# A change to a kernel

A Trainium2 kernel in Tile for eight cores. Each change is traced through the code before it is run; then its result is given, and at the end why.

## The inputs

From the reference program:

~~~python
D_MODEL = 1024
BATCH = 1
SEQ = 256
DEPTH = 2
HEAD_DIM = 64
MOBA_HEADS = 4
MOBA_BLOCK = 256
MOBA_TOPK = 3
SWA_Q_HEADS = 4
SWA_KV_HEADS = 2
SWA_WINDOW = 128
DIFF_HEADS = 4
DIFF_V_DIM = 2 * HEAD_DIM
A_Q = MOBA_HEADS * HEAD_DIM
B_Q = SWA_Q_HEADS * HEAD_DIM
B_KV = SWA_KV_HEADS * HEAD_DIM
C_QK = DIFF_HEADS * 2 * HEAD_DIM
C_V = DIFF_HEADS * DIFF_V_DIM
N_BRANCH = 3
SPLIT_SIZES = (A_Q, A_Q, A_Q, B_Q, B_KV, B_KV, C_QK, C_QK, C_V, N_BRANCH * D_MODEL)
IN_COLS = A_Q * 3 + B_Q + 2 * B_KV + 2 * C_QK + C_V + N_BRANCH * D_MODEL
D_FF = 2816
FFN_HALF = 0.5
ROPE_THETA = 10000.0
Q_BLOCK = 128
EPS = 1e-6
NEG = -1e30
kernel_name = "hybrid_moba_swa_diff_macaron"
_drawn_inputs = setup_float32
def setup_float32(seed: int = 0) -> dict:
    key = jax.random.key(0)
    ks = jax.random.split(key, 32)
    L, D, F, dh = DEPTH, D_MODEL, D_FF, HEAD_DIM
    def w(k, shape, fan_in):
        return jax.random.normal(k, shape, jnp.float32) * fan_in ** -0.5
    def gain(k, shape):
        return 1.0 + 0.02 * jax.random.normal(k, shape, jnp.float32)
    def small(k, shape, sc):
        return sc * jax.random.normal(k, shape, jnp.float32)
    return {
        "x": jax.random.normal(ks[0], (BATCH, SEQ, D), jnp.float32),
        "ffn1_norm": gain(ks[1], (L, D)),
        "ffn1_w_gate": w(ks[2], (L, D, F), D),
        "ffn1_w_up": w(ks[3], (L, D, F), D),
        "ffn1_w_down": w(ks[4], (L, F, D), F),
        "mix_norm": gain(ks[5], (L, D)),
        "w_in": w(ks[6], (L, D, IN_COLS), D),
        "moba_q_norm": gain(ks[7], (L, dh)),
        "moba_k_norm": gain(ks[8], (L, dh)),
        "swa_q_norm": gain(ks[9], (L, dh)),
        "swa_k_norm": gain(ks[10], (L, dh)),
        "swa_sinks": small(ks[11], (L, SWA_Q_HEADS), 0.5),
        "diff_q_norm": gain(ks[12], (L, dh)),
        "diff_k_norm": gain(ks[13], (L, dh)),
        "diff_lambda_q1": small(ks[14], (L, dh), 0.1),
        "diff_lambda_k1": small(ks[15], (L, dh), 0.1),
        "diff_lambda_q2": small(ks[16], (L, dh), 0.1),
        "diff_lambda_k2": small(ks[17], (L, dh), 0.1),
        "diff_subln": gain(ks[18], (L, DIFF_V_DIM)),
        "w_branch_a": w(ks[19], (L, A_Q, D), A_Q),
        "w_branch_b": w(ks[20], (L, B_Q, D), B_Q),
        "w_branch_c": w(ks[21], (L, C_V, D), C_V),
        "w_out": w(ks[22], (L, D, D), D),
        "ffn2_norm": gain(ks[23], (L, D)),
        "ffn2_w_gate": w(ks[24], (L, D, F), D),
        "ffn2_w_up": w(ks[25], (L, D, F), D),
        "ffn2_w_down": w(ks[26], (L, F, D), F),
    }
def setup_float32(seed=0):
    import zlib
    import numpy as np
    out = dict(_drawn_inputs(seed))
    spreads = {}
    factors = {'ffn1_norm': 3.959,
     'moba_q_norm': 8.0,
     'moba_k_norm': 8.0,
     'swa_q_norm': 8.0,
     'swa_k_norm': 8.0,
     'swa_sinks': 200.0,
     'diff_q_norm': 5.961,
     'diff_k_norm': 5.378,
     'diff_subln': 14.348,
     'ffn2_norm': 5.393}
    for name, (base, spread) in spreads.items():
        noise = np.random.default_rng([zlib.crc32(name.encode()), seed]).standard_normal(out[name].shape)
        drawn = base * np.exp(spread * noise) if base else spread * noise
        out[name] = __import__('jax').numpy.asarray(drawn.astype(out[name].dtype))
    for name, factor in factors.items():
        out[name] = (out[name] * factor).astype(out[name].dtype)
    return out
def setup_inputs():
    return {k: jnp.asarray(v).astype(jnp.bfloat16) for k, v in setup_float32(0).items()}
~~~

## The kernel

This version passes the check below. Parts that the changes do not touch are left out, as marked.

~~~python
import math
import numpy as np
from concourse import mybir
import concourse.bass as bass
A = mybir.ActivationFunctionType
OP = mybir.AluOpType
AX = mybir.AxisListType
F32, F16, BF, I32 = mybir.dt.float32, mybir.dt.float16, mybir.dt.bfloat16, mybir.dt.int32
G = [list(range(8))]
CORES = ("core_a", "core_b", "hbm")
MAGIC = 1597463007.0
def input_shard_spec():
    s = {}
    for f in ("ffn1", "ffn2"):
        s[f + "_w_gate"] = (None, None, CORES)
        s[f + "_w_up"] = (None, None, CORES)
        s[f + "_w_down"] = (None, CORES, None)
    for b in "abc":
        s["w_branch_" + b] = (None, None, CORES)
    s["w_out"] = (None, CORES, None)
    return s
def _constants():
# ... lines 23 to 36 left out
    for c in range(8):
# ... lines 38 to 46 left out
        for h in range(2):
            qa = h * 128 + q
            ok = (k <= qa) & ((qa - k < 128) if swa else True)
            mask[c, :, h, 0] = np.where(ok, 0.0, -1e30)
            qc = h * 128 + par * 64 + (q % 64)
            mask[c, :, h, 1] = np.where(k <= qc, 0.0, -1e30)
    return uni, per, mask.reshape(8, 128, 1024)
class Step:
    def __init__(self, eng, cost, deps, fn, lat, t0):
        self.eng, self.cost, self.fn, self.lat, self.t0 = eng, cost, fn, lat, t0
        self.deps = [d for d in deps if d is not None]
        self.users = []
        self.half = 0
class Order:
    def __init__(self):
        self.steps = []
    def add(self, eng, cost, deps, fn, lat=0.14, t0=0.0):
        s = Step(eng, cost, deps, fn, lat, t0)
        for d in s.deps:
            d.users.append(s)
        s.n = len(self.steps)
        self.steps.append(s)
        return s
    def place(self, prio):
        left = [len(s.deps) for s in self.steps]
        at = [s.t0 for s in self.steps]
        ready = {s for s in self.steps if not s.deps}
        free, seq = {}, []
        while ready:
            first = min(max(at[s.n], free.get(s.eng, 0.0)) for s in ready)
            s = max((s for s in ready if max(at[s.n], free.get(s.eng, 0.0)) <= first + 1e-9),
                    key=lambda s: (-at[s.n] if s.eng == "DMA" else prio[s.n]))
            end = first + s.cost
            free[s.eng] = end
            seq.append((first, s))
            ready.remove(s)
            for u in s.users:
                left[u.n] -= 1
                at[u.n] = max(at[u.n], end + s.lat)
                if left[u.n] == 0:
                    ready.add(u)
        assert len(seq) == len(self.steps)
        return max(t + s.cost for t, s in seq), seq
    def emit(self, tries):
        rank = np.zeros(len(self.steps))
        for s in reversed(self.steps):
            rank[s.n] = s.cost + s.lat + max([rank[u.n] for u in s.users], default=0.0)
        half = np.array([s.half for s in self.steps], dtype=float)
        rng = np.random.RandomState(0)
        best = None
        for b in (0.0, 4.0, -4.0, 10.0, -10.0, 30.0, -30.0):
            r = self.place(rank + b * half)
            if best is None or r[0] < best[0]:
                best, prio = r, rank + b * half
        for i in range(tries):
            p = prio + rng.randn(len(rank)) * (rng.rand(len(rank)) < 0.05) * 8.0
            r = self.place(p)
            if r[0] <= best[0]:
                best, prio = r, p
        for t, s in best[1]:
            s.start = t
            s.fn()
        return best[0]
def kernel(tc, ins, outs):
    nc = tc.nc
    out = outs[0]
    V, S, GP, PE, SY = nc.vector, nc.scalar, nc.gpsimd, nc.tensor, nc.sync
    uni_np, per_np, mask_np = _constants()
    uni_d = nc.inline_tensor(uni_np, name="c_uni")
    per_d = nc.inline_tensor(per_np, name="c_per")
    idb_d = nc.inline_tensor(np.eye(128).astype(mybir.dt.np(BF)), name="c_idb")
    mask_d = nc.inline_tensor(mask_np.astype(mybir.dt.np(BF)), name="c_mask")
    pid = SY.partition_id()
    S.preload_act_table_set("natural_log_exp_and_others")
    x = ins["x"]
    pool = tc.sbuf_pool(name="w", bufs=1)
    w1 = tc.sbuf_pool(name="w1", bufs=1)
    psum = tc.psum_pool(name="ps", bufs=1)
    with pool as pool, w1 as w1, psum as psum:
        def bank(n):
            return psum.tile([128, 512], F32, name="bank" + n, tag="bank" + n)
        def st(shape, dt, name):
            return pool.tile(shape, dt, name=name)
        idb = st([128, 128], BF, "idb")
        uni = st([128, 384], F32, "uni")
        per = st([128, 80], F32, "per")
        xo = st([32, 1024], BF, "xo")
        grow = st([50, 128], BF, "grow")
        S.dma_start(out=idb[:], in_=idb_d[:, :])
        for h in range(2):
            SY.dma_start(out=xo[h * 16:(h + 1) * 16, :], in_=x[0, bass.ds(pid * 16 + h * 128, 16), :])
        for i, n in enumerate(["ffn1_norm", "mix_norm", "ffn2_norm"]):
            S.dma_start(out=grow[i * 16:(i + 1) * 16, :], in_=ins[n][:, :].rearrange("l (c p) -> (l c) p", p=128))
        S.dma_start(out=grow[48:50, :], in_=ins["diff_subln"][:, :])
        W = [dict(), dict()]
        issued = []
        FLY = 3
        od = Order()
        pieces = {}
        def wload(out, in_, key, kb, fly=FLY):
            d = SY.dma_start(out=out, in_=in_)
            n = len(issued)
            if n >= fly:
                tc.add_manual_dep(d.ins, issued[-fly][0].ins.name,
                                  mybir.DependencyInfo(mybir.DependencyClass.Sync, mybir.DependencyReason.DATA),
                                  reason="weight loads in flight")
            s = od.add("DMA", kb * 0.388 if kb > 0 else -kb * 0.728, [issued[-fly][1]] if n >= fly else [], lambda: None,
                       lat=1.6, t0=3.0 + 0.4 * n)
            issued.append((d, s))
            pieces.setdefault(key, []).append(s)
        def load_ffn(l, f):
            w = W[l][f] = dict(
                g=st([128, 8, 384], BF, f"wg{l}{f}"),
                u=st([128, 8, 384], BF, f"wu{l}{f}"),
                d=st([128, 3, 1024], BF, f"wd{l}{f}"),
            )
            gd = ins[f + "_w_gate"][l].rearrange("(c p) n -> p c n", p=128)
            ud = ins[f + "_w_up"][l].rearrange("(c p) n -> p c n", p=128)
            dd = ins[f + "_w_down"][l]
            GP.memset(w["g"][:, :, 352:384], 0.0)
            GP.memset(w["u"][:, :, 352:384], 0.0)
            for m, src in (("g", gd), ("u", ud)):
                for a in (0, 4):
# ... lines 170 to 173 left out
        def load_mix(l):
            w = W[l]
            w["qkv"] = st([128, 8, 576], BF, f"wqkv{l}")
            w["gate"] = st([128, 8, 3, 128], BF, f"wgate{l}")
            w["bab"] = st([64, 8, 128], BF, f"wbab{l}")
            w["bc"] = st([128, 4, 128], BF, f"wbc{l}")
            w["out"] = st([128, 1024], BF, f"wo{l}")
            wi = ins["w_in"][l].rearrange("(c p) n -> p c n", p=128)
            hd = pid // 2
# ... lines 183 to 220 left out
        ones = st([128, 128], BF, "ones")
# ... lines 222 to 227 left out
        S.activation(out=gT[:], in_=gps[:, 0:50], func=A.Copy)
# ... lines 229 to 238 left out
        gsub = st([128, 2], F32, "gsub")
        CG, SG, coef, sinkc = {}, {}, [], []
        def small_tables():
            V.tensor_copy(out=idt[:], in_=idb[:])
            for l in range(2):
                V.tensor_scalar(out=gsub[:, l:l + 1], in0=gT[:, 48 + l:49 + l], scalar1=0.2 + 0.6 * math.exp(-0.3 * l), scalar2=None, op0=OP.mult)
            V.tensor_copy(out=sel16[:], in_=per[:, 0:64])
        def rope_tables(l):
            sflag, mflag = per[:, 64:65], per[:, 65:66]
            g6 = w1.tile([128, 6, 64], F32, name=f"g6_{l}", tag="g6")
            for d, s in ((0, 4), (1, 4), (2, 5), (3, 5)):
                GP.tensor_copy(out=g6[:, d], in_=gb[:, s, l])
            g6t = w1.tile([128, 2, 64], F32, name=f"g6t{l}", tag="g6t")
            for d, m, s in ((4, 0, 2), (5, 1, 3)):
                GP.tensor_scalar(out=g6[:, d], in0=gb[:, s, l], scalar1=sflag, scalar2=None, op0=OP.mult)
                GP.tensor_scalar(out=g6t[:, d - 4], in0=gb[:, m, l], scalar1=mflag, scalar2=None, op0=OP.mult)
            GP.tensor_tensor(out=g6[:, 4:6], in0=g6[:, 4:6], in1=g6t[:], op=OP.add)
            for h in range(2):
                cg = CG[l, h] = st([128, 6, 2, 32], F16 if l else F32, f"cg{l}{h}")
                sg = SG[l, h] = st([128, 6, 2, 32], F16 if l else F32, f"sg{l}{h}")
                cos = uni[:, 128 + h * 64:128 + h * 64 + 32]
                sin = (uni[:, 320 + h * 32:352 + h * 32], uni[:, 128 + h * 64 + 32:128 + h * 64 + 64])
                g4 = g6[:].rearrange("p g (a d) -> p g a d", a=2)
                for a in range(2):
                    GP.tensor_tensor(out=cg[:, :, a], in0=g4[:, :, a], in1=cos.unsqueeze(1).to_broadcast([128, 6, 32]), op=OP.mult)
                    GP.tensor_tensor(out=sg[:, :, a], in0=g4[:, :, 1 - a], in1=sin[a].unsqueeze(1).to_broadcast([128, 6, 32]), op=OP.mult)
        def scalars(l):
            li = 0.8 - 0.6 * math.exp(-0.3 * l)
            lp = w1.tile([128, 2, 64], F32, name=f"lp{l}", tag="lp")
            ls = st([128, 2], F32, f"ls{l}")
            for i in range(2):
                V.tensor_tensor(out=lp[:, i], in0=lb[:, 2 * i, l], in1=lb[:, 2 * i + 1, l], op=OP.mult)
            V.tensor_reduce(out=ls[:], in_=lp[:], axis=AX.X, op=OP.add)
            S.activation(out=ls[:], in_=ls[:], func=A.Exp)
            cf = st([128, 1], F32, f"cf{l}")
            V.scalar_tensor_tensor(out=cf[:], in0=ls[:, 0:1], scalar=li, in1=ls[:, 1:2], op0=OP.add, op1=OP.subtract)
            V.scalar_tensor_tensor(out=cf[:], in0=cf[:], scalar=per[:, 67:68], in1=per[:, 66:67], op0=OP.mult, op1=OP.add)
            coef.append(cf)
            s4 = st([128, 4], F32, f"s4{l}")
            sv = st([128, 1], F32, f"sv{l}")
            sb = st([128, 1], BF, f"sb{l}")
            V.tensor_tensor(out=s4[:], in0=sk[:, l], in1=per[:, 68:72], op=OP.mult)
            V.tensor_reduce(out=sv[:], in_=s4[:], axis=AX.X, op=OP.add)
            V.tensor_scalar(out=sb[:], in0=sv[:], scalar1=8.0, scalar2=per[:, 72:73], op0=OP.mult, op1=OP.add)
            sinkc.append(sb)
        PEe, AC, DV, PO = "PE", "ACT", "DVE", "POOL"
        def act(n):
            return 0.095 + 0.00083 * n
        def dve(n):
            return 0.065 + 0.00104 * n
        class Half:
            def __init__(self, h):
                self.h = h
                self.readers = {b: [] for b in "ABCD"}
                self.x = []
                self.T = {}
            def add(self, eng, cost, deps, fn, lat=0.14, t0=0.0):
                s = od.add(eng, cost, deps, fn, lat, t0)
                s.half = self.h
                return s
            def bank(self, b):
                return bank(f"{self.h}{b}")
            def tile(self, shape, dt, name, tag=None):
                return w1.tile(shape, dt, name=f"{name}_{self.h}", tag=f"{tag or name}_{self.h}")
        def gather(H, sends, dst_shapes, dts):
            h = H.h
            dsts = [w1.tile([s[0], 8, s[1]], dt, name=f"ag{i}_{h}", tag=f"ag{i}_{h}") for i, (s, dt) in enumerate(zip(dst_shapes, dts))]
            with tc.collective(replica_groups=G, shared_outs=[d[:] for d in dsts], sems=1, stream=f"s{h}") as cc:
                (recv,) = cc.sems
                inc = 0
                for d, s in zip(dsts, sends):
                    inc += cc.remote_dma_broadcast_einops(d[:], s, remote_sem=recv, repeat="R p f -> S p R f")
                cc.wait_inc(recv, inc, acquire=[d[:] for d in dsts])
            return dsts
        def alltoall(H, send, F, dt):
            dst = w1.tile([128, 8, F], dt, name=f"aa{H.h}", tag=f"aa{H.h}")
            with tc.collective(replica_groups=G, shared_outs=[dst[:]], sems=1, stream=f"s{H.h}") as cc:
                (recv,) = cc.sems
                inc = cc.remote_dma_broadcast_einops(dst[:], send, remote_sem=recv, rearrange="R p S f -> S p R f")
                cc.wait_inc(recv, inc, acquire=[dst[:]])
            return dst
        def exchange(H, size, deps, fn):
            p = H.add(PO, 0.3, deps, fn, lat=0.3)
            return H.add("DMA", size, [p], lambda: None, lat=0.45)
        def add_rsqrt(H, src, shape, scale, tag, dep, key):
            n = int(np.prod(shape[1:]))
            def ln():
                y = H.T[key] = H.tile(shape, F32, "ry" + tag)
                S.activation(out=y[:], in_=src(), func=A.Ln, scale=scale, bias=eps[:])
            def ex():
                y = H.T[key]
                S.activation(out=y[:], in_=y[:], func=A.Exp, scale=-0.5)
            a = H.add(AC, act(n), [dep], ln)
            return a, H.add(AC, act(n), [a], ex)
        def add_norm(H, l, ni, hl, tmaj):
            h, T = H.h, H.T
            def sq():
                t = T["sq"] = H.tile([128, 8, 16], BF, "sq")
                S.activation(out=t[:], in_=xT[h][:], func=A.Square)
            def xg():
                t = T["xg"] = H.tile([128, 8, 16], F32, "xg")
                gcol = gT[:, ni * 16 + l * 8: ni * 16 + l * 8 + 8]
                V.tensor_tensor(out=t[:], in0=xT[h][:], in1=gcol.unsqueeze(2).to_broadcast([128, 8, 16]), op=OP.mult)
            def ss():
                sp = T["sp"] = H.bank("B")
                for c in range(8):
                    PE.matmul(sp[:, 0:16], lhsT=ones[:], rhs=T["sq"][:, c, :], start=(c == 0), stop=(c == 7))
            a = H.add(AC, act(128), H.x, sq, t0=5.0 + 0.7 * h)
            b = H.add(DV, dve(128), H.x, xg, t0=5.0 + 0.7 * h)
            c = H.add(PEe, 0.25, [a] + H.readers["B"], ss)
            d, e = add_rsqrt(H, lambda: T["sp"][:, 0:16], [128, 16], 1.0 / 1024, "n", c, "rn")
            H.readers["B"] = [d]
            shp = [128, 16, 8] if tmaj else [128, 8, 16]
            ct = (lambda t: t[:].rearrange("p t c -> p c t")) if tmaj else (lambda t: t[:])
            def scale():
                rb = T["rn"][:].unsqueeze(1).to_broadcast([128, 8, 16])
                hi = T["hi"] = H.tile(shp, F16, "xhi")
                if not hl:
                    V.tensor_tensor(out=ct(hi), in0=T["xg"][:], in1=rb, op=OP.mult)
                    T["sends"] = [hi]
                    return
                xn = H.tile([128, 8, 16], F32, "xn", "qsq")
                lo = H.tile(shp, F16, "xlo")
                V.tensor_tensor(out=xn[:], in0=T["xg"][:], in1=rb, op=OP.mult)
                V.tensor_copy(out=ct(hi), in_=xn[:])
                V.tensor_tensor(out=ct(lo), in0=xn[:], in1=ct(hi), op=OP.subtract)
                T["sends"] = [hi, lo]
            def send():
                n = len(T["sends"])
                d = gather(H, [s[:].rearrange("p a b -> p (a b)") for s in T["sends"]], [(128, 128)] * n, [F16] * n)
                if tmaj:
                    T["xs"] = [t[:].rearrange("p r (t c) -> p (r t) c", c=8) for t in d]
                else:
                    T["xs"] = [t[:].rearrange("p r (c t) -> p r c t", c=8) for t in d]
            f = H.add(DV, dve(128) * (3 if hl else 1), [b, e], scale)
            return exchange(H, 0.73 * (2 if hl else 1), [f], send)
        def add_residual(H, lhs, rhs, KT, coef, hp, deps, banks):
            h, T = H.h, H.T
            dt = F32 if hp else F16
            def down(half):
                def f():
                    ps = T["dn", half] = H.bank(banks[half])
                    for cc_ in range(4):
                        c = half * 4 + cc_
                        for k in range(KT):
                            PE.matmul(ps[:, cc_ * 128:(cc_ + 1) * 128], lhsT=lhs(k, c), rhs=rhs(k), start=(k == 0), stop=(k == KT - 1))
                return f
            def evac(eng, half, lo, n):
                def f():
                    if half == 0:
                        T["send"] = w1.tile([128, 8, 8, 16], dt, name=f"send{h}", tag=f"send{h}")
                    sv = T["send"][:].rearrange("p r c t -> p c r t")[:, half * 4 + lo:half * 4 + lo + n]
                    pv = T["dn", half][:, lo * 128:(lo + n) * 128].rearrange("p (c r t) -> p c r t", c=n, r=8)
                    if eng == AC:
                        S.activation(out=sv, in_=pv, func=A.Copy)
                    else:
                        V.tensor_copy(out=sv, in_=pv)
                return f
            d0 = H.add(PEe, 0.068 * 4 * KT, deps + H.readers[banks[0]], down(0))
            d1 = H.add(PEe, 0.068 * 4 * KT, [d0] + deps + H.readers[banks[1]], down(1))
            e0 = H.add(AC, act(512), [d0], evac(AC, 0, 0, 4))
            e1 = H.add(DV, dve(256), [d1, e0], evac(DV, 1, 0, 2), lat=0.05)
            e2 = H.add(AC, act(256), [d1, e0], evac(AC, 1, 2, 2))
            H.readers[banks[0]], H.readers[banks[1]] = [e0], [e1, e2]
            def send():
                T["aa"] = alltoall(H, T["send"][:].rearrange("p r c t -> p r (c t)"), 128, dt)
            x = exchange(H, 1.46 if hp else 0.73, [e0, e1, e2], send)
            if hp:
                def red():
                    r = T["red"] = H.tile([128, 128], F32, "red", "qk")
                    V.tensor_reduce(out=r[:], in_=T["aa"][:].rearrange("p s f -> p f s"), axis=AX.X, op=OP.add)
                r = H.add(DV, dve(1024), [x], red)
            else:
                def red():
                    rp = T["red"] = H.bank("A")
                    for s in range(8):
                        PE.matmul(rp[:, 0:128], lhsT=idt[:], rhs=T["aa"][:, s, :], start=(s == 0), stop=(s == 7))
                r = H.add(PEe, 0.068 * 8, [x] + H.readers["A"], red)
            def upd():
                xf = xT[h][:].rearrange("p c t -> p (c t)")
                V.scalar_tensor_tensor(out=xf, in0=T["red"][:, 0:128], scalar=coef, in1=xf, op0=OP.mult, op1=OP.add)
            u = H.add(DV, dve(128), [r] + H.x, upd)
            if not hp:
                H.readers["A"] = [u]
            H.x = [u]
        def add_sigmoid(H, z, n, tag, dep, gate_mult):
            T = H.T
            def clamp():
                T["z" + tag] = H.tile([128, n], F32, "z" + tag, {"f0": "qt1", "f1": "qsq"}.get(tag))
                V.tensor_scalar(out=T["z" + tag][:], in0=z(), scalar1=-60.0, scalar2=None, op0=OP.max)
            def e1():
                T["s" + tag] = H.tile([128, n], F32, "s" + tag, {"f0": "qt2", "f1": "sg"}.get(tag))
                S.activation(out=T["s" + tag][:], in_=T["z" + tag][:], func=A.Exp, scale=-1.0)
            def ln():
                S.activation(out=T["s" + tag][:], in_=T["s" + tag][:], func=A.Ln, bias=1.0)
            def e2():
                S.activation(out=T["s" + tag][:], in_=T["s" + tag][:], func=A.Exp, scale=-1.0)
            def mul():
                V.tensor_tensor(out=T["s" + tag][:], in0=T["z" + tag][:], in1=T["s" + tag][:], op=OP.mult)
            c = H.add(DV, dve(n), [dep], clamp)
            s = c
# ... lines 440 to 444 left out
        def add_ffn(H, l, f, hl, hp):
            T = H.T
# ... lines 447 to 449 left out
            def proj(m, j, first):
                def fn():
                    xs = T["xs"]
                    if first:
                        T["p" + m] = H.bank("A" if m == "g" else "B")
                    o = T["p" + m][:, j * 128:(j + 1) * 128].rearrange("p (r t) -> p r t", r=8)
                    k, tot = 0, 8 * len(xs)
                    for c in range(8):
                        for xx in xs:
                            PE.matmul(o, lhsT=w[m][:, c, j * 128:(j + 1) * 128], rhs=xx[:, :, c, :], start=(k == 0), stop=(k == tot - 1))
                            k += 1
                return fn
            mm = 0.068 * 8 * nx
            P = {}
# ... lines 464 to 470 left out
            def hm(o, n, tag):
                def fn():
                    T["h" + tag] = H.tile([128, n], F16, "h" + tag, {"f0": "qk"}.get(tag))
                    V.tensor_tensor(out=T["h" + tag][:], in0=T["s" + tag][:], in1=T["pu"][:, o:o + n], op=OP.mult)
                return fn
# ... lines 476 to 478 left out
            K = [128, 128, 96]
            def rhs(k):
                t = T["hf0"][:, k * 128:(k + 1) * 128] if k < 2 else T["hf1"][:]
                return t[:K[k], :]
            add_residual(H, lambda k, c: w["d"][:K[k], k, c * 128:(c + 1) * 128], rhs, 3, 0.5, hp, [h01, h2] + pieces[l, f, "d"], "CD")
        def add_qkv(H, l, hp, kv):
# ... lines 485 to 490 left out
            def pq():
                t = T["pq"] = H.bank("A")
                xs = T["xs"]
                k, tot = 0, 8 * len(xs)
                for c in range(8):
                    for xx in xs:
                        PE.matmul(t[:, 0:384], lhsT=xx[:, :, c], rhs=w["qkv"][:, c, 0:384], start=(k == 0), stop=(k == tot - 1))
                        k += 1
            def pv():
                t = T["pv"] = H.bank("B")
                for c in range(8):
                    PE.matmul(t[:, 0:192], lhsT=T["xs"][0][:, :, c], rhs=w["qkv"][:, c, 384:576], start=(c == 0), stop=(c == 7))
            def pg():
                t = T["pgate"] = H.bank("C")
                for i in range(3):
                    for c in range(8):
                        PE.matmul(t[:, i * 128:(i + 1) * 128], lhsT=w["gate"][:, c, i, :], rhs=T["xs"][0][:, :, c], start=(c == 0), stop=(c == 7))
            def vcopy():
                S.activation(out=kv["v"][h][:], in_=T["pv"][:, 0:192], func=A.Copy)
            def sq():
                t = T["qsq"] = H.tile([128, 6, 64], F32, "qsq")
                S.activation(out=t[:], in_=T["pq"][:, 0:384].rearrange("p (g d) -> p g d", g=6), func=A.Square)
            def ssum():
                t = T["qss"] = H.tile([128, 6], F32, "qss")
                V.tensor_reduce(out=t[:], in_=T["qsq"][:], axis=AX.X, op=OP.add)
            def q6():
                return T["pq"][:, 0:384].rearrange("p (g a d) -> p g a d", g=6, a=2)
            def t1():
                t = T["qt1"] = H.tile([128, 6, 2, 32], d2, f"qt1{l}", "qt1")
                V.tensor_tensor(out=t[:], in0=q6(), in1=CG[l, h][:], op=OP.mult)
            def t2(a):
                def f():
                    if a == 0:
                        T["qt2"] = H.tile([128, 6, 2, 32], d2, f"qt2{l}", "qt2")
                    V.tensor_tensor(out=T["qt2"][:, :, a], in0=q6()[:, :, 1 - a], in1=SG[l, h][:, :, a], op=OP.mult)
                return f
            def radd():
                V.tensor_tensor(out=T["qt1"][:], in0=T["qt1"][:], in1=T["qt2"][:], op=OP.add)
            def qscale():
                t = T["qk"] = H.tile([128, 384], dt, f"qk{l}", "qk")
                V.tensor_tensor(out=t[:].rearrange("p (g d) -> p g d", g=6), in0=T["qt1"][:].rearrange("p g a d -> p g (a d)"),
                                in1=T["rq"][:].unsqueeze(2).to_broadcast([128, 6, 64]), op=OP.mult)
            def trans(kind):
                def f():
                    qk = T["qk"]
                    if kind == 0:
                        t = T["pt0"] = H.bank("D")
                        PE.matmul(t[0:64, 192:320], lhsT=qk[:, 256:320], rhs=ident[dt], start=True, stop=True)
                        PE.matmul(t[0:64, 320:448], lhsT=qk[:, 320:384], rhs=ident[dt], start=True, stop=True)
                    else:
                        t = T["pt0"]
                        PE.matmul(t[:, 0:64], lhsT=qk[:, 0:128], rhs=sel[dt], start=True, stop=True)
                        PE.matmul(t[:, 64:192], lhsT=qk[:, 128:256], rhs=ident[dt], start=True, stop=True)
                return f
            def qT(k):
                def f():
                    pt = T["pt0"]
                    if k == 0:
                        T["qT"] = H.tile([128, 192], dt, f"qT{l}", "qT")
                        V.tensor_copy(out=T["qT"][0:64, 64:192], in_=pt[0:64, 192:320])
                    elif k == 1:
                        S.activation(out=kv["kab"][:, h * 128:(h + 1) * 128], in_=pt[0:64, 320:448], func=A.Copy)
                    elif k == 2:
                        V.tensor_copy(out=T["qT"][:, 0:64], in_=pt[:, 0:64])
                    else:
                        S.activation(out=kv["kc"][:, h * 128:(h + 1) * 128], in_=pt[:, 64:192], func=A.Copy)
                return f
            R = H.readers
# ... lines 559 to 584 left out
        def add_attn(H, l, hp, kv, q0, q1):
            T, h, R = H.T, H.h, H.readers
            K = (h + 1) * 128
# ... lines 588 to 590 left out
            def s_ab():
                t = T["sab"] = H.bank("A")
                PE.matmul(t[:, 0:K], lhsT=T["qT"][0:64, 64:192], rhs=kab[:, 0:K], start=True, stop=False)
                PE.matmul(t[:, 0:K], lhsT=idb[:], rhs=maskb[:, h, 0, 0:K], start=False, stop=True)
                PE.matmul(t[:, K:K + 1], lhsT=idb[:], rhs=sinkc[l][:], start=True, stop=True)
            def s_d():
                t = T["sd"] = H.bank("B")
                for m in range(2):
                    sl = slice(64 * m, 64 * m + 64)
                    PE.matmul(t[sl, 0:K], lhsT=T["qT"][sl, 0:64], rhs=kc[sl, 0:K], start=True, stop=False, skip_group_check=True)
                PE.matmul(t[:, 0:K], lhsT=idb[:], rhs=maskb[:, h, 1, 0:K], start=False, stop=True, skip_group_check=True)
            def smax(i):
                def f():
                    t = T["st", i] = H.tile([128, 4], F32, f"st{i}")
                    V.tensor_reduce(out=t[:, 0:1], in_=T[("sab", "sd")[i]][:, 0:K + 1 - i], axis=AX.X, op=OP.max)
                return f
            def sneg(i):
                def f():
                    t = T["st", i]
                    V.tensor_scalar(out=t[:, 1:2], in0=t[:, 0:1], scalar1=-0.125, scalar2=None, op0=OP.mult)
                return f
            def sexp(i):
                def f():
                    t = T["st", i]
                    p = T["P", i] = H.tile([128, 257 - i], F16, f"P{i}", f"qt{i + 1}")
                    S.activation(out=p[:, 0:K + 1 - i], in_=T[("sab", "sd")[i]][:, 0:K + 1 - i], func=A.Exp, scale=0.125, bias=t[:, 1:2], accum_out=t[:, 2:3])
                return f
            def srec(i):
                def f():
                    t = T["st", i]
                    V.reciprocal(out=t[:, 3:4], in_=t[:, 2:3])
                return f
            def diag(i):
                def f():
                    d = T["D", i] = H.tile([128, 64 if i else 128], F16, f"D{i}")
                    if i:
                        V.tensor_scalar(out=d[:], in0=uni[:, 256:320], scalar1=T["st", i][:, 3:4], scalar2=coef[l][:], op0=OP.mult, op1=OP.mult)
                    else:
                        V.tensor_scalar(out=d[:], in0=uni[:, 0:128], scalar1=T["st", i][:, 3:4], scalar2=None, op0=OP.mult)
                return f
            def ptr(i):
                w = 64 if i else 128
                def f():
                    t = T["pa", i] = H.bank("CD"[1 - i])
                    for kt in range(h + 1):
                        PE.matmul(t[:, kt * w:kt * w + w], lhsT=T["P", i][:, kt * 128:kt * 128 + 128], rhs=T["D", i][:], start=True, stop=True)
                return f
            def acopy(i):
                n = (64 if i else 128) * (h + 1)
                def f():
                    t = T["aT", i] = H.tile([128, 128 if i else 256], F16, f"aT{i}", None if i else "qsq")
                    if i:
                        V.tensor_copy(out=t[:, 0:n], in_=T["pa", i][:, 0:n])
                    else:
                        S.activation(out=t[:, 0:n], in_=T["pa", i][:, 0:n], func=A.Copy)
                return f
            def av(i):
                def f():
                    t = T["po", i] = H.bank("AB"[i])
                    for kt in range(h + 1):
                        if i:
                            PE.matmul(t[:, 0:64], lhsT=vs[kt][:, 64:192], rhs=T["aT", 1][:, kt * 64:kt * 64 + 64], start=(kt == 0), stop=(kt == h))
                        else:
                            PE.matmul(t[0:64, 0:128], lhsT=vs[kt][:, 0:64], rhs=T["aT", 0][:, kt * 128:kt * 128 + 128], start=(kt == 0), stop=(kt == h))
                return f
            sab = H.add(PEe, (0.05 + 0.00045 * K) * (f32 + 1), [q0] + [k["kab"] for k in ks] + R["A"] + [kv["scal"]], s_ab)
            sd = H.add(PEe, (0.05 + 0.00045 * K) * (2 * f32 + 1), [q1] + [k["kc"] for k in ks] + R["B"], s_d)
            av_ = []
            for i, s, b in ((0, sab, "D"), (1, sd, "C")):
                mx = H.add(DV, dve(K), [s], smax(i))
                ng = H.add(DV, 0.07, [mx], sneg(i))
                ex = H.add(AC, act(K) + 0.09, [ng], sexp(i))
                R["AB"[i]] = [mx, ex]
                rc = H.add(DV, 0.08, [ex], srec(i))
                dg = H.add(DV, dve(64 if i else 128), [rc], diag(i))
                pt = H.add(PEe, 0.08 * (h + 1), [dg, ex] + R[b], ptr(i))
                n = (64 if i else 128) * (h + 1)
                cp = H.add(DV if i else AC, dve(n) if i else act(n), [pt], acopy(i))
                R[b] = [cp]
                av_.append(H.add(PEe, 0.08 * (h + 1), [cp] + [k["v"] for k in ks] + R["AB"[i]], av(i)))
            def oabc():
                t = T["oab"] = H.tile([64, 128], F16, "oab")
                S.activation(out=t[:], in_=T["po", 0][0:64, 0:128], func=A.Copy)
            def osq():
                t = T["osq"] = H.tile([128, 64], BF, "osq")
                S.activation(out=t[:], in_=T["po", 1][:, 0:64], func=A.Square)
            def oss():
                t = T["pss"] = H.bank("C")
                PE.matmul(t[:, 0:64], lhsT=ones[:], rhs=T["osq"][:], start=True, stop=True)
            def ocs():
                t = T["oc"] = H.tile([128, 64], F16, "oc")
                V.scalar_tensor_tensor(out=t[:], in0=T["po", 1][:, 0:64], scalar=gsub[:, l:l + 1], in1=T["ro"][:], op0=OP.mult, op1=OP.mult)
            o1 = H.add(AC, act(128), [av_[0]], oabc)
            R["A"] = [o1]
            o2 = H.add(AC, act(64), [av_[1]], osq)
            o3 = H.add(PEe, 0.1, [o2] + R["C"], oss)
            o4, o5 = add_rsqrt(H, lambda: T["pss"][:, 0:64], [128, 64], 1.0 / 128, "o", o3, "ro")
            R["C"] = [o4]
            o6 = H.add(DV, dve(64), [o5], ocs)
            R["B"] = [o6]
            def send():
                T["od"] = gather(H, [T["oc"][:], T["oab"][:]], [(128, 64), (64, 128)], [F16, F16])
            return exchange(H, 0.73, [o1, o6], send)
        def add_merge(H, l, ag, gs):
            T, R = H.T, H.readers
            w = W[l]
            def py():
                oc, oab = T["od"]
                t = T["py"] = H.bank("C")
                for i in range(2):
                    for r in range(4):
                        PE.matmul(t[:, i * 128:(i + 1) * 128], lhsT=w["bab"][:, i * 4 + r, :], rhs=oab[:, i * 4 + r, :], start=(r == 0), stop=(r == 3))
                for r in range(4):
                    PE.matmul(t[:, 256:384].rearrange("p (a t) -> p a t", a=2), lhsT=w["bc"][:, r, :], rhs=oc[:, 2 * r:2 * r + 2, :], start=(r == 0), stop=(r == 3))
            def mul():
                t = T["gm"] = H.tile([128, 384], F16, "gm", "zg")
                V.tensor_tensor(out=t[:], in0=T["sg"][:], in1=T["py"][:, 0:384], op=OP.mult)
            def add1():
                t = T["gm"]
                V.tensor_tensor(out=t[:, 0:128], in0=t[:, 0:128], in1=t[:, 128:256], op=OP.add)
            def add2():
                t = T["gm"]
                m = T["mg"] = H.tile([128, 128], F16, "mg")
                V.tensor_tensor(out=m[:], in0=t[:, 0:128], in1=t[:, 256:384], op=OP.add)
            p = H.add(PEe, 0.068 * 12, [ag] + pieces[l, "mix", "br"] + R["C"], py)
            a = H.add(DV, dve(384), [p, gs], mul)
            R["C"] = [a]
            b = H.add(DV, 0.14, [a], add1)
            c = H.add(DV, 0.14, [b], add2)
            add_residual(H, lambda k, c: w["out"][:, c * 128:(c + 1) * 128], lambda k: T["mg"][:], 1, 1.0, False, [c] + pieces[l, "mix", "out"], "AB")
        def add_out(H):
            T, h, R = H.T, H.h, H.readers
            def ob():
                t = T["ob"] = H.tile([128, 128], BF, "ob")
                V.tensor_copy(out=t[:], in_=xT[h][:].rearrange("p c t -> p (c t)"))
            def send():
                (T["fin"],) = gather(H, [T["ob"][:]], [(128, 128)], [BF])
            def shuf(i):
                def f():
                    if i == 0:
                        T["ot"] = w1.tile([128, 8, 128], BF, name=f"ot{h}", tag=f"aa{h}")
                    sl = slice(i * 4, i * 4 + 4)
                    src = T["fin"][:].rearrange("p r (c t) -> p c r t", c=8)[:, sl]
                    dst = T["ot"][:].rearrange("p c (r t) -> p c r t", t=16)[:, sl]
                    if i == 0:
                        V.tensor_copy(out=dst, in_=src)
                    else:
                        S.activation(out=dst, in_=src, func=A.Copy)
                return f
            def tr(i):
                def f():
                    t = T["pf", i] = H.bank("CD"[i])
                    for c in range(4):
                        PE.matmul(t[:, c * 128:(c + 1) * 128], lhsT=T["ot"][:, i * 4 + c, :], rhs=idb[:], start=True, stop=True)
                return f
            def ev(i):
                def f():
                    if i == 0:
                        T["of"] = w1.tile([128, 1024], BF, name=f"of{h}", tag=f"send{h}")
                    o = T["of"][:, i * 512:(i + 1) * 512]
                    if i:
                        V.tensor_copy(out=o, in_=T["pf", i][:])
                    else:
                        S.activation(out=o, in_=T["pf", i][:], func=A.Copy)
                    SY.dma_start(out=out[0, h * 128:(h + 1) * 128, i * 512:(i + 1) * 512], in_=o)
                return f
            a = H.add(DV, dve(128), H.x, ob)
            x = exchange(H, 0.73, [a], send)
            s0 = H.add(DV, dve(512), [x], shuf(0))
            s1 = H.add(AC, act(512), [x, s0], shuf(1))
            t0 = H.add(PEe, 0.3, [s0] + R["C"], tr(0))
            t1 = H.add(PEe, 0.3, [s1] + R["D"], tr(1))
            H.add(AC, act(512), [t0], ev(0), lat=2.0)
            H.add(DV, dve(512), [t1, t0], ev(1), lat=2.0)
        halves = [Half(h) for h in range(2)]
        H0 = halves[0]
        tb = []
        d = None
        for l in range(2):
            a = H0.add("GP", 9.0 if l == 0 else 7.0, [d or smalls], (lambda l: lambda: rope_tables(l))(l))
            b = H0.add(DV, 1.6, [smalls], (lambda l: lambda: (small_tables() if l == 0 else None, scalars(l)))(l), lat=0.5)
            d = a
            tb.append((a, b))
        for l in range(2):
            hp = l == 0
            dt = F32 if hp else F16
            for H in halves:
                add_ffn(H, l, "ffn1", hp, hp)
            kv = dict(kc=st([128, 256], dt, f"kc{l}"), kab=st([64, 256], dt, f"kab{l}"),
                      v=[st([128, 192], F16, f"v{l}{h}") for h in range(2)], steps=[None, None], tables=tb[l][0], scal=tb[l][1])
            for H in halves:
                q0, q1, gs = add_qkv(H, l, hp, kv)
                ag = add_attn(H, l, hp, kv, q0, q1)
                add_merge(H, l, ag, gs)
            for H in halves:
                add_ffn(H, l, "ffn2", False, False)
        for H in halves:
            add_out(H)
        E_ = mybir.EngineType
        with tc.manual_schedule(engines={E_.PE, E_.Activation, E_.DVE}):
            print("EST", od.emit(60))
~~~

## The check

Each version is built for the chip and then run in the instruction-level simulator with its race detector on. The run must end, and the outputs must be finite and agree with the reference within bounds. A version can fail by a data race, a semaphore race, a deadlock, NaN or inf, wrong values, a read of memory that it has not written, or a refusal by the build. The simulator fills memory that was never written with NaN and refuses most reads of bytes that still belong to an earlier tile. Tile gives a tile its slot at its first write; tiles of one tag take their slots in the order in which the code first writes them, while other ready work may be reordered; a deadlock over slots is found when the kernel is built. The race detector takes semaphore waits and drains, with what follows from them, as order. Queue order serves between TensorE's matmuls and transposes, except in the row-tile case below; on another engine it does not order a compute instruction's write after an earlier compute instruction's read, whatever the distance. It also counts as data races, when nothing orders them, two engines on one PSUM bank and 32-partition quadrant, reads included; two matmuls from different row tiles of one tiling mode into one bank and quadrant; and two Pool instructions in which different Q7 cores both read or both write the same 16 partitions, the cores being counted from each operand's start partition. A wait on an engine's compute instruction covers its earlier compute instructions. Most reads of SBUF or PSUM bytes last written under another tensor's name are refused, padding included.

## Change 1, to the kernel above

~~~diff
--- before.py
+++ after.py
@@ -87,7 +87,7 @@
                     ready.add(u)
         assert len(seq) == len(self.steps)
         return max(t + s.cost for t, s in seq), seq
-    def emit(self, tries):
+    def emit(self, tries, warm):
         rank = np.zeros(len(self.steps))
         for s in reversed(self.steps):
             rank[s.n] = s.cost + s.lat + max([rank[u.n] for u in s.users], default=0.0)
@@ -103,8 +103,13 @@
             r = self.place(p)
             if r[0] <= best[0]:
                 best, prio = r, p
+        end = 0.5
         for t, s in best[1]:
             s.start = t
+            if s.eng == "PE":
+                for i in range(int((t - end - 0.4) / 0.107)):
+                    warm()
+                end = t + s.cost
             s.fn()
         return best[0]
 def kernel(tc, ins, outs):
@@ -123,8 +128,9 @@
     w1 = tc.sbuf_pool(name="w1", bufs=1)
     psum = tc.psum_pool(name="ps", bufs=1)
     with pool as pool, w1 as w1, psum as psum:
+        bank0a = psum.tile([128, 512], F32, name="bank0A")
         def bank(n):
-            return psum.tile([128, 512], F32, name="bank" + n, tag="bank" + n)
+            return psum.tile([128, 384 if n[1] == "A" else 512], F32, name="bank" + n, tag="bank" + n)
         def st(shape, dt, name):
             return pool.tile(shape, dt, name=name)
         idb = st([128, 128], BF, "idb")
@@ -300,16 +306,14 @@
                 return bank(f"{self.h}{b}")
             def tile(self, shape, dt, name, tag=None):
                 return w1.tile(shape, dt, name=f"{name}_{self.h}", tag=f"{tag or name}_{self.h}")
-        def gather(H, sends, dst_shapes, dts):
+        def gather(H, send, shape, dt):
             h = H.h
-            dsts = [w1.tile([s[0], 8, s[1]], dt, name=f"ag{i}_{h}", tag=f"ag{i}_{h}") for i, (s, dt) in enumerate(zip(dst_shapes, dts))]
-            with tc.collective(replica_groups=G, shared_outs=[d[:] for d in dsts], sems=1, stream=f"s{h}") as cc:
+            dst = w1.tile([shape[0], 8, shape[1]], dt, name=f"ag_{h}", tag=f"ag_{h}")
+            with tc.collective(replica_groups=G, shared_outs=[dst[:]], sems=1, stream=f"s{h}") as cc:
                 (recv,) = cc.sems
-                inc = 0
-                for d, s in zip(dsts, sends):
-                    inc += cc.remote_dma_broadcast_einops(d[:], s, remote_sem=recv, repeat="R p f -> S p R f")
-                cc.wait_inc(recv, inc, acquire=[d[:] for d in dsts])
-            return dsts
+                inc = cc.remote_dma_broadcast_einops(dst[:], send, remote_sem=recv, repeat="R p f -> S p R f")
+                cc.wait_inc(recv, inc, acquire=[dst[:]])
+            return dst
         def alltoall(H, send, F, dt):
             dst = w1.tile([128, 8, F], dt, name=f"aa{H.h}", tag=f"aa{H.h}")
             with tc.collective(replica_groups=G, shared_outs=[dst[:]], sems=1, stream=f"s{H.h}") as cc:
@@ -348,30 +352,33 @@
             c = H.add(PEe, 0.25, [a] + H.readers["B"], ss)
             d, e = add_rsqrt(H, lambda: T["sp"][:, 0:16], [128, 16], 1.0 / 1024, "n", c, "rn")
             H.readers["B"] = [d]
-            shp = [128, 16, 8] if tmaj else [128, 8, 16]
-            ct = (lambda t: t[:].rearrange("p t c -> p c t")) if tmaj else (lambda t: t[:])
+            nx = 2 if hl else 1
             def scale():
                 rb = T["rn"][:].unsqueeze(1).to_broadcast([128, 8, 16])
-                hi = T["hi"] = H.tile(shp, F16, "xhi")
+                if tmaj:
+                    t = T["snd"] = H.tile([128, 16, 8, nx], F16, f"xs{nx}t", f"xs{nx}")
+                    parts = [t[:, :, :, k].rearrange("p t c -> p c t") for k in range(nx)]
+                else:
+                    t = T["snd"] = H.tile([128, nx, 8, 16], F16, f"xs{nx}", f"xs{nx}")
+                    parts = [t[:, k] for k in range(nx)]
                 if not hl:
-                    V.tensor_tensor(out=ct(hi), in0=T["xg"][:], in1=rb, op=OP.mult)
-                    T["sends"] = [hi]
+                    V.tensor_tensor(out=parts[0], in0=T["xg"][:], in1=rb, op=OP.mult)
                     return
                 xn = H.tile([128, 8, 16], F32, "xn", "qsq")
-                lo = H.tile(shp, F16, "xlo")
                 V.tensor_tensor(out=xn[:], in0=T["xg"][:], in1=rb, op=OP.mult)
-                V.tensor_copy(out=ct(hi), in_=xn[:])
-                V.tensor_tensor(out=ct(lo), in0=xn[:], in1=ct(hi), op=OP.subtract)
-                T["sends"] = [hi, lo]
+                V.tensor_copy(out=parts[0], in_=xn[:])
+                V.tensor_tensor(out=parts[1], in0=xn[:], in1=parts[0], op=OP.subtract)
             def send():
-                n = len(T["sends"])
-                d = gather(H, [s[:].rearrange("p a b -> p (a b)") for s in T["sends"]], [(128, 128)] * n, [F16] * n)
+                t = T["snd"][:].rearrange("p a b c -> p (a b c)")
+                d = gather(H, t, [128, 128 * nx], F16)[:]
                 if tmaj:
-                    T["xs"] = [t[:].rearrange("p r (t c) -> p (r t) c", c=8) for t in d]
+                    v = d.rearrange("p r (t c k) -> p (r t) c k", c=8, k=nx)
+                    T["xs"] = [v[:, :, :, k] for k in range(nx)]
                 else:
-                    T["xs"] = [t[:].rearrange("p r (c t) -> p r c t", c=8) for t in d]
+                    v = d.rearrange("p r (k c t) -> p k r c t", c=8, k=nx)
+                    T["xs"] = [v[:, k] for k in range(nx)]
             f = H.add(DV, dve(128) * (3 if hl else 1), [b, e], scale)
-            return exchange(H, 0.73 * (2 if hl else 1), [f], send)
+            return exchange(H, 0.73 * nx, [f], send)
         def add_residual(H, lhs, rhs, KT, coef, hp, deps, banks):
             h, T = H.h, H.T
             dt = F32 if hp else F16
@@ -669,8 +676,7 @@
                 R[b] = [cp]
                 av_.append(H.add(PEe, 0.08 * (h + 1), [cp] + [k["v"] for k in ks] + R["AB"[i]], av(i)))
             def oabc():
-                t = T["oab"] = H.tile([64, 128], F16, "oab")
-                S.activation(out=t[:], in_=T["po", 0][0:64, 0:128], func=A.Copy)
+                S.activation(out=osend[h][0:64, 64:192], in_=T["po", 0][0:64, 0:128], func=A.Copy)
             def osq():
                 t = T["osq"] = H.tile([128, 64], BF, "osq")
                 S.activation(out=t[:], in_=T["po", 1][:, 0:64], func=A.Square)
@@ -678,8 +684,7 @@
                 t = T["pss"] = H.bank("C")
                 PE.matmul(t[:, 0:64], lhsT=ones[:], rhs=T["osq"][:], start=True, stop=True)
             def ocs():
-                t = T["oc"] = H.tile([128, 64], F16, "oc")
-                V.scalar_tensor_tensor(out=t[:], in0=T["po", 1][:, 0:64], scalar=gsub[:, l:l + 1], in1=T["ro"][:], op0=OP.mult, op1=OP.mult)
+                V.scalar_tensor_tensor(out=osend[h][:, 0:64], in0=T["po", 1][:, 0:64], scalar=gsub[:, l:l + 1], in1=T["ro"][:], op0=OP.mult, op1=OP.mult)
             o1 = H.add(AC, act(128), [av_[0]], oabc)
             R["A"] = [o1]
             o2 = H.add(AC, act(64), [av_[1]], osq)
@@ -689,14 +694,14 @@
             o6 = H.add(DV, dve(64), [o5], ocs)
             R["B"] = [o6]
             def send():
-                T["od"] = gather(H, [T["oc"][:], T["oab"][:]], [(128, 64), (64, 128)], [F16, F16])
-            return exchange(H, 0.73, [o1, o6], send)
+                T["od"] = gather(H, osend[h][:], [128, 192], F16)
+            return exchange(H, 0.55, [o1, o6], send)
         def add_merge(H, l, ag, gs):
             T, R = H.T, H.readers
             w = W[l]
             def py():
-                oc, oab = T["od"]
-                t = T["py"] = H.bank("C")
+                oc, oab = T["od"][:, :, 0:64], T["od"][0:64, :, 64:192]
+                t = T["py"] = H.bank("A")
                 for i in range(2):
                     for r in range(4):
                         PE.matmul(t[:, i * 128:(i + 1) * 128], lhsT=w["bab"][:, i * 4 + r, :], rhs=oab[:, i * 4 + r, :], start=(r == 0), stop=(r == 3))
@@ -712,19 +717,19 @@
                 t = T["gm"]
                 m = T["mg"] = H.tile([128, 128], F16, "mg")
                 V.tensor_tensor(out=m[:], in0=t[:, 0:128], in1=t[:, 256:384], op=OP.add)
-            p = H.add(PEe, 0.068 * 12, [ag] + pieces[l, "mix", "br"] + R["C"], py)
+            p = H.add(PEe, 0.068 * 12, [ag] + pieces[l, "mix", "br"] + R["A"], py)
             a = H.add(DV, dve(384), [p, gs], mul)
-            R["C"] = [a]
+            R["A"] = [a]
             b = H.add(DV, 0.14, [a], add1)
             c = H.add(DV, 0.14, [b], add2)
-            add_residual(H, lambda k, c: w["out"][:, c * 128:(c + 1) * 128], lambda k: T["mg"][:], 1, 1.0, False, [c] + pieces[l, "mix", "out"], "AB")
+            add_residual(H, lambda k, c: w["out"][:, c * 128:(c + 1) * 128], lambda k: T["mg"][:], 1, 1.0, False, [c] + pieces[l, "mix", "out"], "CD")
         def add_out(H):
             T, h, R = H.T, H.h, H.readers
             def ob():
                 t = T["ob"] = H.tile([128, 128], BF, "ob")
                 V.tensor_copy(out=t[:], in_=xT[h][:].rearrange("p c t -> p (c t)"))
             def send():
-                (T["fin"],) = gather(H, [T["ob"][:]], [(128, 128)], [BF])
+                T["fin"] = gather(H, T["ob"][:], [128, 128], BF)
             def shuf(i):
                 def f():
                     if i == 0:
@@ -763,6 +768,11 @@
             H.add(AC, act(512), [t0], ev(0), lat=2.0)
             H.add(DV, dve(512), [t1, t0], ev(1), lat=2.0)
         halves = [Half(h) for h in range(2)]
+        osend = [st([128, 192], F16, f"osend{h}") for h in range(2)]
+        for h in range(2):
+            GP.memset(osend[h][64:128, 64:192], 0.0)
+        def warm():
+            PE.matmul(bank0a[:, 384:512], lhsT=ones[:], rhs=ones[:], start=True, stop=True)
         H0 = halves[0]
         tb = []
         d = None
@@ -788,4 +798,4 @@
             add_out(H)
         E_ = mybir.EngineType
         with tc.manual_schedule(engines={E_.PE, E_.Activation, E_.DVE}):
-            print("EST", od.emit(60))
+            print("EST", od.emit(60, warm)); print("XCH", [(round(s.start,1),s.half) for s in sorted(od.steps,key=lambda s:s.start) if s.eng=="DMA" and s.lat==0.45])
~~~

### Trace

1. Hunks in order, without judgement.
 - `emit(self, tries, warm)`: in gaps of the planned PE timeline it emits `warm()` calls before `s.fn()`.
 - `bank0a = psum.tile([128, 512], F32, name="bank0A")`: a PSUM tile with no `tag`. `bank(n)` now gives 384 columns for both A banks, with tags `bank0A` and `bank1A`.
 - `gather`: one send and one destination, tag `ag_{h}`, one increment.
 - `add_norm`: hi and lo packed in one tile, tags `xs2` and `xs1`; receive views are re-cut.
 - `oabc`/`ocs`: write into persistent `osend[h]`, [128, 192] F16.
 - `add_merge`: `py` moves from bank C to A, residual from "AB" to "CD".
 - `add_out`: `T["fin"]` is the tile itself.
 - End: `osend` allocation, a memset of its unused quarter, `warm`, the call and a print.

2. How many warm matmuls are emitted, and when? `end = 0.5` at first. The first `add_norm` PE step needs `sq`, with `t0=5.0`, cost 0.095 + 0.106 and lat 0.14, so it starts no earlier than about 5.34. If no PE step listed in the schedule comes before it, `int((5.34 - 0.5 - 0.4) / 0.107)` is 41 warms before it. Next, between half 1's `ss` and the first gate projection stand Ln, Exp, three vector ops and an exchange of 0.3 + 0.3 + 1.46 + 0.45, so more warms are emitted there. All of these precede any scheduled write of bank 0A by half 0's `proj("g", 0, first)`.

3. Do warms also come after bank 0A has been used? Take the end of the kernel. After the later of the two final `red` steps on PE come `upd` (0.2 + 0.14), `ob` (0.2 + 0.14), the exchange (1.78), `shuf(0)` (0.6 + 0.14), then `tr(0)`: over 3 µs. The only other PE steps that can come before that `tr(0)` are the other half's two `tr`, 0.3 each. They cut the idle time into at most three gaps, totalling over 2.4, so one gap exceeds 0.507 and yields at least one warm. The tables, first projections and both layers have by then used bank 0A many times. The last warm therefore lies after those uses in PE order, whichever priority `emit` picks.

4. Which slot does `bank0a` get? The pool is `tc.psum_pool(name="ps", bufs=1)`. Does a tile with a name and no tag take its name as tag? The code itself answers: `st` does `return pool.tile(shape, dt, name=name)` from one line, with no tag and one buffer, and `idb`, `uni`, `per` and the weights it makes are alive together throughout. One common tag for that line would give them a single slot. So the name acts as tag, and `bank0a` has tag `bank0A`, precisely the tag `bank("0A")` gives. If the tag were instead something distinct, there would be nine tags: 0A to 0D, 1A to 1D and `bank0a`. Each is padded to one bank, and the Trainium skill's PSUM page gives 8 banks of 2 KiB per partition; nine need 18 KiB of 16 KiB. The narrower 384-column A tile (1536 bytes) does not free a quarter bank for another tile, since padding brings it back to 2048.

5. With the shared tag and one slot, does the order resolve? The tile `bank0a` takes the slot at its first warm. It is released after all its accessors, and its last is the last warm of step 3. Half 0's gate projection then calls `H.bank("A")`: a new tile of tag `bank0A`, whose first matmul needs that one slot. PE is in `tc.manual_schedule(engines={E_.PE, ...})`, so its order is the order emitted: early warms, projection, ..., later warms. The projection waits for the release, the release waits for the last warm, and the last warm stands behind the projection on PE. That is a closed cycle. Would it help if some setup tile took bank 0A first (the lines around `gps` are left out)? No: that one is released after its reader, `bank0a` takes the slot next, and the later projection still waits. If a scheduled 0A tile came before the first warm, the next one of the many later 0A tiles would be caught, or the first warm's tile would be held in the same way.

6. Would the two tiles just alias, since 0:384 and 384:512 are disjoint columns? Nothing printed makes one a view of the other; `bank(n)` makes a fresh tile each time. Were they aliased, a warm write on PE beside an ACT or DVE read of bank 0A would collide, as the PSUM page warns even for disjoint columns. That is not reached first.

7. The rest, briefly. `osend` bytes: cols 0:64 by `ocs` on 128 partitions, cols 64:192 of partitions 0–63 by `oabc`, of 64–127 by `GP.memset`; all 128 × 192 are written before `send`, under one name. GpSimd on SBUF is legal. Layer 1 rewrites after layer 0's gather; the tile history orders that. Closed.

8. Packed sends: tmaj [16, 8, nx] is cut back as `(t c k)` with c=8, and t=16 follows; not tmaj [nx, 8, 16] is cut back as `(k c t)`. Both agree with their writes. `T["xs"][i][:, :, c, :]` is [p, r, t] and the qkv form `[:, :, c]` is [p, 128]. `T["od"][:, :, 0:64]` and `[0:64, :, 64:192]` match `py`. Closed by the shapes.

9. Narrow bank A: the largest uses are 384 (`pq`, gate projection, `py`), 257 (scores with sink), 128 (`red`). All fit. `py` waits on `R["A"]`, and the merge residual on C and D readers, so the dependency lists moved with the banks. `warm` reads `ones` on both sides, BF, 128 × 128 output in one bank: legal, and `ones` is a persistent tile used likewise in `ss`; its fill is left out.

10. Weighing: the slot cycle on tag `bank0A` is met at the build on every schedule; only another tag rule would turn it into a ninth-bank space refusal. The collision of step 6 and everything else come later or close. The forecast is a deadlock over the slot of `bank0A`.

Verdict before the run: it deadlocks (chance of passing: 4 in 100).

### Result

The version deadlocked.

~~~text
concourse.bass_interp.DeadlockException: Deadlock detected!
Tile bank0A_406 (needed by I-407, InstMatmult from kernel.py::466) is waiting for a slot of tag 'bank0A' (without tag= or offset=, a tile's tag is its name) of pool 'ps' (bufs=1); all of that tag's slots are held by bank0A_106.
If the tiles on a line above must be live at the same time, raise bufs= for their tag or give some of them another tag.
Core 0, ins I-408, InstMatmult from kernel.py::466 deadlocked waiting for instruction I-407, InstMatmult from kernel.py::466 to start in instruction I-408
Core 0, ins I-409, InstMatmult from kernel.py::466 deadlocked waiting for instruction I-408, InstMatmult from kernel.py::466 to start in instruction I-409
Core 0, ins I-417, InstMatmult from kernel.py::466 deadlocked waiting for instruction I-416, InstMatmult from kernels/tile_own_4
~~~

## Trying a fix

Step 5 found this cycle. Its gate projection is I-407 at kernel.py::466, needing bank0A_406; step 4's shared tag explains the one slot held by bank0A_106, by its account `bank0a`. I-408 and I-409 queue behind; the cut line names I-417. Each warm must write the current 0A tile.

~~~diff
--- before.py
+++ after.py
@@ -129,7 +129,7 @@
     psum = tc.psum_pool(name="ps", bufs=1)
     with pool as pool, w1 as w1, psum as psum:
-        bank0a = psum.tile([128, 512], F32, name="bank0A")
+        spare = [None]
         def bank(n):
-            return psum.tile([128, 384 if n[1] == "A" else 512], F32, name="bank" + n, tag="bank" + n)
+            return psum.tile([128, 384 if n == "1A" else 512], F32, name="bank" + n, tag="bank" + n)
         def st(shape, dt, name):
             return pool.tile(shape, dt, name=name)
@@ -304,5 +304,8 @@
                 return s
             def bank(self, b):
-                return bank(f"{self.h}{b}")
+                t = bank(f"{self.h}{b}")
+                if self.h == 0 and b == "A":
+                    spare[0] = t
+                return t
             def tile(self, shape, dt, name, tag=None):
                 return w1.tile(shape, dt, name=f"{name}_{self.h}", tag=f"{tag or name}_{self.h}")
@@ -773,5 +776,7 @@
             GP.memset(osend[h][64:128, 64:192], 0.0)
         def warm():
-            PE.matmul(bank0a[:, 384:512], lhsT=ones[:], rhs=ones[:], start=True, stop=True)
+            if spare[0] is None:
+                spare[0] = bank("0A")
+            PE.matmul(spare[0][:, 384:512], lhsT=ones[:], rhs=ones[:], start=True, stop=True)
         H0 = halves[0]
         tb = []
~~~

No warm touches a 0A tile after its successor is made, so releases point backwards. PSUM stays at eight banks. Sharing one tensor lets Tile order warms against ACT and DVE bank accesses. `start=True` clears bits, but the printed bank-A groups close within their steps, and data stays. Columns 384:512 are unused by printed work. Left-out bank users and faults hidden behind the deadlock in the packed gathers remain; passing is likely. Chance of passing: 82 in 100.

The patched version passed the check.

The run confirms that the slot cycle is gone and that the checker met no other fault; the patched version was not run on a chip. The patch cures the fault. It gives up the 384-column width of 0A and the separate tile for the warms, so that Tile also makes warms and the ACT and DVE accesses to the current 0A tile wait for one another. "Each warm must write the current 0A tile" asks too much: no warm's tile may outlive the first write of a later tile of its tag. The pass does not test the packed gathers alone.

## Why change 1 failed

The rule that decides the case: a tile without `tag=` or `offset=` takes its name as tag, and with `bufs=1` a later tile of that tag waits until the last access to the earlier one. The message states the tag rule and the code passes `bufs=1`; that the holder is `bank0a`, kept alive by later warms, comes from the code. In the kernel before the change neither `bank0a` nor `warm` existed: each 0A tile was short-lived and freed after its readers.

On a chip. The build stops while the instructions are being ordered, so no program exists and nothing reaches a chip.

The trace in hindsight. The forecast was right, and steps 4 and 5 decided it. The message confirms the tag rule, which step 4 had inferred from `st`, and so removes its nine-tag alternative.

Step 2 is false in "Next, between half 1's `ss` and the first gate projection": the chain after half 1's `ss` leads to half 1's projections, and half 0's projection does not wait for it. Half 0's own exchange leaves a gap for warms too, so nothing rests on it.

Two smaller slips change nothing either. Step 1 calls the part of `osend` that the memset fills a quarter: 64 of 128 partitions by 128 of 192 columns is a third. Step 3 counts the tables among the users of bank 0A, but the printed `rope_tables`, `small_tables` and `scalars` touch no PSUM.

Step 5 allowed for setup uses of bank 0A in left-out lines; its conclusion did not need them. Step 6 says that a warm beside an ACT or DVE read "would collide" if the two were aliased. The patched version does put both in one tile, and its pass shows that the checker met no collision: Tile makes two engines on one bank of one tile wait for each other. Step 9 left the fill of `ones` to unseen lines.

To carry over. When a change adds a long-lived tile without `tag=` or `offset=` to a pool with `bufs=1`, compare its name with every tag in that pool: an equal one shares the slot, and uses of the long-lived tile that a fixed engine order places both before and after the other tile's first write close a cycle.
